# A change to a kernel

A Trainium2 kernel in Tile for eight cores. Each change is traced through the code before it is run; then its result is given, and at the end why.

## The inputs

From the reference program:

~~~python
D_MODEL = 1024
BATCH = 1
SEQ = 512
DEPTH = 2
GRID_W = 64
CTX_LEN = 256
HEAD_DIM = 64
MIX_W = D_MODEL
POOL_W = MIX_W // 4
POOL_WINDOWS = (2, 4, 8, 16)
POOL_GW = POOL_W // len(POOL_WINDOWS)
ATT_W = MIX_W // 2
ATT_HEADS = ATT_W // HEAD_DIM
ATT_KV_HEADS = max(1, ATT_HEADS // 4)
ATT_GROUP = ATT_HEADS // ATT_KV_HEADS
ATT_KV_W = ATT_KV_HEADS * HEAD_DIM
WINDOW = 128
ATT_BLOCK = 128
HG_VW = MIX_W - POOL_W - ATT_W
HG_HEADS = HG_VW // HEAD_DIM
HG_DK = HEAD_DIM
HG_DV = HEAD_DIM
HG_KW = HG_HEADS * HG_DK
HG_CHUNK = 64
IN_SIZES = (POOL_W, ATT_W, ATT_KV_W, ATT_KV_W, HG_KW, HG_KW, HG_KW, HG_VW, HG_VW)
IN_W = sum(IN_SIZES)
D_FF = 4 * D_MODEL
ROPE_BASE = 10000.0
EPS = 1e-6
NEG_BIG = -1e30
kernel_name = "hybrid_pool_swa_hgrn2_prefix_dit"
_drawn_inputs = setup_float32
def setup_float32(seed: int = 0) -> dict:
    key = jax.random.key(0)
    ks = jax.random.split(key, 20)
    nrm = lambda k, shape, s: jax.random.normal(k, shape, jnp.float32) * s
    return {
        'x': nrm(ks[0], (BATCH, SEQ, D_MODEL), 1.0),
        'c': nrm(ks[1], (BATCH, D_MODEL), 1.0),
        'ctx': nrm(ks[2], (BATCH, CTX_LEN, D_MODEL), 1.0),
        'c_ctx': nrm(ks[3], (D_MODEL,), 1.0),
        'w_ada': nrm(ks[4], (DEPTH, D_MODEL, 6 * D_MODEL), D_MODEL ** -0.5),
        'b_ada': nrm(ks[5], (DEPTH, 6 * D_MODEL), 0.02),
        'norm1_w': 1.0 + nrm(ks[6], (DEPTH, D_MODEL), 0.1),
        'w_in': nrm(ks[7], (DEPTH, D_MODEL, IN_W), D_MODEL ** -0.5),
        'pool_w': nrm(ks[8], (DEPTH, len(POOL_WINDOWS), POOL_GW, POOL_GW), POOL_GW ** -0.5),
        'pool_scale': 1.0 + nrm(ks[9], (DEPTH, POOL_W), 0.1),
        'attn_sink': nrm(ks[10], (DEPTH, ATT_HEADS), 0.5),
        'hg_lower': nrm(ks[11], (DEPTH, 2, HG_KW), 0.5),
        'hg_norm_w': 1.0 + nrm(ks[12], (DEPTH, HG_DV), 0.1),
        'w_out': nrm(ks[13], (DEPTH, MIX_W, D_MODEL), MIX_W ** -0.5),
        'norm2_w': 1.0 + nrm(ks[14], (DEPTH, D_MODEL), 0.1),
        'w_mlp1': nrm(ks[15], (DEPTH, D_MODEL, D_FF), D_MODEL ** -0.5),
        'w_mlp2': nrm(ks[16], (DEPTH, D_FF, D_MODEL), D_FF ** -0.5),
        'final_norm_w': 1.0 + nrm(ks[17], (D_MODEL,), 0.1),
    }
def setup_float32(seed=0):
    import zlib
    import numpy as np
    out = dict(_drawn_inputs(seed))
    spreads = {}
    factors = {'attn_sink': 8.0, 'hg_lower': 8.0}
    for name, (base, spread) in spreads.items():
        noise = np.random.default_rng([zlib.crc32(name.encode()), seed]).standard_normal(out[name].shape)
        drawn = base * np.exp(spread * noise) if base else spread * noise
        out[name] = __import__('jax').numpy.asarray(drawn.astype(out[name].dtype))
    for name, factor in factors.items():
        out[name] = (out[name] * factor).astype(out[name].dtype)
    return out
def setup_inputs():
    return {k: jnp.asarray(v).astype(jnp.bfloat16) for k, v in setup_float32(0).items()}
~~~

## The kernel

This version passes the check below. Parts that the changes do not touch are left out, as marked.

~~~python
from concourse import mybir, bass
import numpy as np
import ml_dtypes
AF = mybir.ActivationFunctionType
ALU = mybir.AluOpType
AX = mybir.AxisListType
BF = mybir.dt.bfloat16
F32 = mybir.dt.float32
U16 = mybir.dt.uint16
G8 = [list(range(8))]
ALL = ("core_a", "core_b", "hbm")
EPS = 1e-6
CH = 32
BIG = 1e36
def input_shard_spec():
    return {
        "x": (None, ALL, None),
        "ctx": (None, ALL, None),
        "w_ada": (None, None, ALL),
        "b_ada": (None, ALL),
        "w_mlp1": (None, None, ALL),
        "w_mlp2": (None, ALL, None),
        "attn_sink": (None, ALL),
        "hg_lower": (None, None, ("core_a", "core_b")),
        "pool_scale": (None, ALL),
    }
# ... lines 27 to 78 left out
def _mask_consts():
    s = np.arange(128)[:, None]
    t = np.arange(128)[None, :]
    same = s // CH == t // CH
    return np.stack([same & (s <= t), same & (s >= t)], 1).astype(np.uint16).reshape(128, 256)
# ... lines 84 to 99 left out
def kernel(tc, ins, outs):
    nc = tc.nc
    act, dve, pool_e, pe = nc.scalar, nc.vector, nc.gpsimd, nc.tensor
    pid = nc.sync.partition_id()
    track = {"on": False}
    class Seq:
        def __init__(self, eng, key):
            self.eng, self.key = eng, key
        def __getattr__(self, name):
            f = getattr(self.eng, name)
            def call(*a, **k):
                r = f(*a, **k)
                if track["on"]:
                    prev = track.get(self.key)
                    if prev is not None:
                        tc.add_manual_dep(r.ins, prev.ins.name, mybir.DependencyInfo(mybir.DependencyClass.NoSync, mybir.DependencyReason.SCHED_ONLY), reason="order")
                    track[self.key] = r
                return r
            return call
    act, dve, pe = Seq(nc.scalar, "act"), Seq(nc.vector, "dve"), Seq(nc.tensor, "pe")
    act.preload_act_table_set("natural_log_exp_and_others")
    with tc.sbuf_pool(name="sb", bufs=1) as sb, tc.psum_pool(name="ps", bufs=1) as ps:
        cnt = [0]
        inlayer = [None]
        def T(shape, dt=BF, name="t", tag=None, bufs=None):
            cnt[0] += 1
            if tag is None:
                if inlayer[0] is None:
                    tag = "%s_%d" % (name, cnt[0])
                else:
                    base = name if name != "t" else "%s_%s_%s" % (name, "x".join(map(str, shape)), "f" if dt == F32 else "b")
                    n = inlayer[0].get(base, 0)
                    inlayer[0][base] = n + 1
                    tag = "%s_%d" % (base, n)
            return sb.tile(shape, dt, name=tag if inlayer[0] is None else "%s_%d" % (name, cnt[0]), tag=tag, bufs=bufs)
        def P1():
            return ps.tile([128, 512], F32, name="p1", tag="p1", bufs=2)
        def PT1():
            return ps.tile([128, 512], F32, name="pt", tag="pt", bufs=1)
        def PJ():
            return ps.tile([128, 512], F32, name="pj", tag="pj", bufs=2)
        def P2():
            return ps.tile([128, 1024], F32, name="p2", tag="p2", bufs=1)
        junk = ps.tile([128, 512], F32, name="junk", tag="junk", bufs=1)
        def dep(a, b):
            tc.add_manual_dep(a.ins, b.ins.name, mybir.DependencyInfo(mybir.DependencyClass.Sync, mybir.DependencyReason.DATA), reason="paced")
        def fill(n):
            for _ in range(n):
                pe.matmul(junk[:], lhsT=ident, rhs=cb[:, 0:512], start=True, stop=True)
        def warm(n, after, src=None):
            if track["on"]:
                return
            with tc.high_priority(offset=-3000):
                for _ in range(n):
                    r = cb[:, 0:512] if src is None else src
                    m = pe.matmul(junk[:, 0:r.shape[1]], lhsT=ident, rhs=r, start=True, stop=True)
                    dep(m, after)
        gate_inst = [None]
        def ld(out, in_):
            i = nc.sync.dma_start(out=out, in_=in_)
            if gate_inst[0] is not None:
                dep(i, gate_inst[0])
        wada0 = T([128, 8, 768], name="wada", tag="wada")
        def ld_wada(w, l, j):
            ld(w[:, :, j * 256:(j + 1) * 256], ins["w_ada"][l, :, j * 256:(j + 1) * 256].rearrange("(k p) c -> p k c", p=128))
# ... lines 165 to 179 left out
        def C(n):
            return cb[:, off[n][0]:off[n][0] + off[n][1]]
# ... lines 182 to 186 left out
        VT = T([128, 44], F32)
        def load_ada1():
            w = T([128, 8, 768], name="wada", tag="wada")
            for j in range(3):
                ld_wada(w, 1, j)
            wada.append(w)
        Wqk, Wn, Wg, Wo, W1, W2 = [], [], [], [], [], []
        sinkT, plw, vecs_in = [], [], []
        def col(l, o, n):
            return ins["w_in"][l][:, bass.ds(o, n)].rearrange("(k p) c -> p k c", p=128)
        def load_qk(l):
            a = T([128, 8, 128], name="wqk", tag="wqk")
            ld(a[:, :, 0:64], col(l, pid * 64 + 256, 64))
            ld(a[:, :, 64:128], col(l, (pid // 4) * 64 + 768, 64))
            Wqk.append(a)
        def load_in(l):
            wi = ins["w_in"][l]
            if l == 1:
                load_qk(l)
            b = T([128, 8, 352], name="wn", tag="wn")
            for i, (o, n) in enumerate(((1024, 64), (1280, 64), (1536, 64))):
                ld(b[:, :, i * 64:(i + 1) * 64], col(l, (pid // 2) * 64 + o, 64))
            ld(b[:, :, 192:224], col(l, pid * 32 + 1792, 32))
            ld(b[:, :, 224:288], col(l, (pid // 4) * 64 + 896, 64))
            ld(b[:, :, 288:352], col(l, (pid // 2) * 64, 64))
            Wn.append(b)
        def load_g(l):
# ... lines 214 to 229 left out
            plw.append(pw)
        def prep(l, after):
            sc, h = vecs_in[l]
            f = sinkT[l][0]
            dep(dve.tensor_copy(f[0:32, 2:3], sc[:]), after)
            dep(dve.tensor_copy(f[:, 3:4], h[:]), after)
        def load_out(l):
            o = T([128, 8, 1024], name="wo", tag="wo")
            wo = ins["w_out"][l]
            ld(o[0:64], wo[256:768, :].rearrange("(r p) c -> p r c", p=64))
            ld(o[64:96], wo[768:1024, :].rearrange("(r p) c -> p r c", p=32))
            ld(o[96:128], wo[0:256, :].rearrange("(r p) c -> p r c", p=32))
            Wo.append(o)
        def load_mlp(l):
            a = T([128, 8, 512], name="w1", tag="w1")
            ld(a[:], ins["w_mlp1"][l].rearrange("(k p) c -> p k c", p=128))
            b = T([128, 4, 1024], name="w2", tag="w2")
            ld(b[:], ins["w_mlp2"][l].rearrange("(k p) c -> p k c", p=128))
            W1.append(a), W2.append(b)
# ... lines 249 to 255 left out
        def load_consts():
            ld(cb[:], cb_d[:, :])
            ld(cf[:], cf_d[:, :])
            ld(mk[:].rearrange("p a b -> p (a b)"), mk_d[:, :])
            ld(bd[:].rearrange("p a b -> p (a b)"), bd_d[bass.ds(pid // 2, 1), :, :].rearrange("g p f -> (g p) f"))
            ld(hl[:].rearrange("p a b c -> p (a b c)"), ins["hg_lower"][:, :, :].rearrange("a b c -> (a b c)")[None, :].to_broadcast([128, 256]))
        load_qk(0)
        ld_wada(wada0, 0, 2)
        AT = T([128, 2, 6, 128], name="AT")
# ... lines 265 to 273 left out
        with tc.collective(replica_groups=G8, shared_outs=shared, sems=28) as cc:
            sems = list(cc.sems)
            def bcast(dst, src, **kw):
                s = sems.pop()
                inc = cc.remote_dma_broadcast_einops(dst, src, remote_sem=s, **kw)
                return lambda: cc.wait_inc(s, inc, acquire=[dst])
            def AG(dst, src):
                return bcast(dst, src, repeat="R p f -> S p R f")
            def AGT2(dst, src):
                ws = [bcast(dst[:, 4 * i:4 * i + 4].rearrange("p k (r t) -> p k r t", r=8), src[:, 4 * i:4 * i + 4], repeat="R p k t -> S p k R t") for i in range(2)]
                return lambda: [w() for w in ws]
            def AGT(dst, src):
                return bcast(dst[:].rearrange("p k (r t) -> p k r t", r=8), src[:], repeat="R p k t -> S p k R t")
            def sigm(r, z, tmp):
                act.activation(tmp, z, AF.Exp, scale=-1.0)
                act.activation(tmp, tmp, AF.Ln, bias=1.0)
                act.activation(r, tmp, AF.Exp, scale=-1.0)
# ... lines 291 to 293 left out
            def silu_c():
                vp = P1()
                pe.matmul(vp[:, 0:16], lhsT=Vc[:], rhs=ident[0:16, 0:16], start=True, stop=True)
                dve.tensor_scalar(cz[:], vp[:, 0:16], -43.0, None, ALU.max)
                sigm(ct[:], cz[:], ct[:])
                dve.tensor_tensor(sil[:].rearrange("p a b -> p (a b)"), cz[:], ct[:], ALU.mult)
            def vecs():
                vp = P1()
                pe.matmul(vp[:, 0:44], lhsT=Vn[:], rhs=ident[0:44, 0:44], start=True, stop=True)
                dve.tensor_copy(VT[:], vp[:, 0:44])
            bT = [VT[:, 0:6], VT[:, 6:12]]
            nw = [[VT[:, 12 + 8 * l:20 + 8 * l], VT[:, 28 + 8 * l:36 + 8 * l]] for l in range(2)]
            def ada_mm(l, p, js, after=None):
                for j in js:
                    for k in range(8):
                        m = pe.matmul(p[:, j * 2:(j + 1) * 2], lhsT=wada[l][:, k, j * 128:(j + 1) * 128], rhs=sil[:, :, k], start=(k == 0), stop=(k == 7))
                        if after is not None:
                            dep(m, after)
            def ada(l, p=None):
                if p is None:
                    p = P1()
                    ada_mm(l, p, range(6))
                m = T([128, 6, 2], name="mT")
                r = dve.tensor_tensor(m[:], p[:, 0:12].rearrange("p (j c) -> p j c", c=2), bT[l][:, :, None].to_broadcast([128, 6, 2]), ALU.add)
                w = AG(mallT[l][:], m[:].rearrange("p j c -> p (j c)"))
                return w, r
            def ada_post(l):
                m = mallT[l][:].rearrange("p r (j c) -> p (r j) c", c=2)
                r = {}
                for i in range(2):
                    A = T([128, 8, 2], F32)
                    B = T([128, 8, 2], F32)
                    dve.scalar_tensor_tensor(A[:], m[:, (3 * i + 1) * 8:(3 * i + 2) * 8, :], 1.0, nw[l][i][:, :, None].to_broadcast([128, 8, 2]), ALU.add, ALU.mult)
                    dve.tensor_copy(B[:], m[:, 3 * i * 8:(3 * i + 1) * 8, :])
                    r["A%d" % i], r["B%d" % i] = A, B
                return r
            def ada_gate(l, r, i, after=None):
                m = mallT[l][:].rearrange("p r (j c) -> p (r j) c", c=2)
                sec = m[:, (3 * i + 2) * 8:(3 * i + 3) * 8, :]
                gm = T([128, 8, 96], name="gm", tag="gm")
                pool_e.tensor_copy(gm[:, :, 0:64], sec[:, :, 0:1].to_broadcast([128, 8, 64]))
                pool_e.tensor_copy(gm[:, :, 64:96], sec[:, :, 1:2].to_broadcast([128, 8, 32]))
                g = T([96, 1024], name="gate", tag="gate%d" % (i * (1 + l)))
                for hf in range(2):
                    p = PJ()
                    for k in range(4):
                        m = pe.matmul(p[0:96, k * 128:(k + 1) * 128], lhsT=gm[:, hf * 4 + k, :], rhs=ident, start=True, stop=True)
                        if after is not None:
                            dep(m, after)
                    act.copy(g[:, hf * 512:(hf + 1) * 512], p[0:96])
                r["G%d" % i] = g
# ... lines 345 to 351 left out
            def diag_rstd(a, b):
                act.activation(st[a:b, 5:6], st[a:b, 4:5], AF.Ln, bias=epst[a:b])
                act.activation(st[a:b, 6:7], st[a:b, 5:6], AF.Exp, scale=-0.5)
                act.activation(dg[a:b, a:b], ident[a:b, a:b], AF.Identity, scale=st[a:b, 6:7])
            def rstd_fin(a, b, n=3):
                dve.reduce_sum(st[a:b, 4:5], st[a:b, 0:n], axis=AX.X)
                diag_rstd(a, b)
            def modL(dst, A, B):
                px, py = PJ(), PJ()
                h = T([128, 8, 64], name="hown")
                at = {0: (px, 0), 1: (px, 1), 4: (px, 2), 5: (px, 3), 2: (py, 0), 3: (py, 1), 6: (py, 2), 7: (py, 3)}
                for k in range(8):
                    t, o = at[k]
                    m = pe.matmul(t[:, o * 64:(o + 1) * 64], lhsT=xn[0:64, k * 128:(k + 1) * 128], rhs=dg[0:64, 0:64], start=True, stop=True)
                warm(6, m)
                ws = []
                for i in range(2):
                    for k in range(4 * i, 4 * i + 4):
                        t, o = at[k]
                        src = t[:, o * 64:(o + 1) * 64]
                        if t is px:
                            dve.tensor_scalar(h[:, k], src, A[:, k, 0:1], B[:, k, 0:1], ALU.mult, ALU.add)
                        else:
                            act.activation(h[:, k], src, AF.Identity, scale=A[:, k, 0:1], bias=B[:, k, 0:1])
                    ws.append(bcast(dst[:, 4 * i:4 * i + 4].rearrange("p k (r t) -> p k r t", r=8), h[:, 4 * i:4 * i + 4], repeat="R p k t -> S p k R t"))
                return h, lambda: [w() for w in ws]
            def modT(a, b, A, B, c, after=None):
# ... lines 379 to 381 left out
                for k in range(8):
                    m = pe.matmul(p[:, k * n:(k + 1) * n], lhsT=(xb if A is None else xn)[a:b, k * 128:(k + 1) * 128], rhs=dg[a:b, a:b], start=True, stop=True)
                    if after is not None:
                        dep(m, after)
# ... lines 386 to 395 left out
            CHK = ((0, 512), (512, 768), (768, 1024))
            def resid(p, a, b, G, last=False, chk=CHK, after=None):
                for i, (c0, c1) in enumerate(chk):
                    cs = slice(c0, c1)
                    ty = T([96, 512], F32, name="ty", tag="ty%d" % (i % 2))
                    tv = ty[a:b, 0:c1 - c0]
                    ti = dve.tensor_tensor(tv, p[i], G[a:b, cs], ALU.mult)
                    if after is not None:
                        dep(ti, after)
                    dve.tensor_tensor(xr[a:b, cs], xr[a:b, cs], tv, ALU.add)
                    if not last:
                        pool_e.tensor_copy(xn[a:b, cs], xr[a:b, cs])
                    act.activation(tv, xr[a:b, cs], AF.Square, scale=1.0 / 32, accum_out=st[a:b, i:i + 1])
# ... lines 409 to 424 left out
            mods = [ada_post(0), None]
            md = mods[0]
            wl()
            def modk(x, k, c):
                if k % 3 == 2 and c == 0:
                    return act.activation(x, x, AF.Identity, scale=md["A0"][:, k, c:c + 1], bias=md["B0"][:, k, c:c + 1])
                return dve.tensor_scalar(x, x, md["A0"][:, k, c:c + 1], md["B0"][:, k, c:c + 1], ALU.mult, ALU.add)
            for k in range(8):
                mi = modk(hTl[0][:, k, :], k, 0)
# ... lines 434 to 439 left out
            for k in range(8):
                mcs.append(modk(hTc[0][:, k, :], k, 1))
            own_l = T([128, 8, 64])
            own_c = T([128, 8, 32])
            for o, rw, c in ((own_l, raw_l, 0), (own_c, raw_c, 1)):
                n = 64 if c == 0 else 32
                pool_e.tensor_tensor(o[:], rw[:], md["A0"][:, :, c:c + 1].to_broadcast([128, 8, n]), ALU.mult)
                pool_e.tensor_tensor(o[:], o[:], md["B0"][:, :, c:c + 1].to_broadcast([128, 8, n]), ALU.add)
            def qk_lat(l):
                qkl = P1()
                for k in range(8):
                    mm = pe.matmul(qkl[:], lhsT=Wqk[l][:, k, :], rhs=hTl[0][:, k, :], start=(k == 0), stop=(k == 7))
                    if k == 0:
                        gate_inst[0] = mm
                sv, inlayer[0] = inlayer[0], None
                if l == 0:
                    load_out(0)
                load_mlp(l)
                if l == 0:
                    load_ada1()
                gate_inst[0] = None
                inlayer[0] = sv
                qb = T([128, 512], name="qb")
                qbi = act.copy(qb[:], qkl[:])
                rp = P1()
                pe.matmul(rp[:], lhsT=C("rot"), rhs=qb[:], start=True, stop=True)
                t1 = T([128, 512])
                t2 = T([128, 512])
                dve.tensor_tensor(t1[:], qb[:], C("cos"), ALU.mult)
                dve.tensor_tensor(t2[:], rp[:], C("sin"), ALU.mult)
                qT = T([64, 512], name="qT")
                kT = T([64, 512], name="kT")
                dve.tensor_tensor(qT[:], t1[0:64], t2[0:64], ALU.add)
                kTi = dve.tensor_tensor(kT[:], t1[64:128], t2[64:128], ALU.add)
                return qT, kT, kTi, mm
            def lower_bound(after):
                lb = T([128, 2, 64], F32, name="lb", tag="lb")
                oml = T([128, 2, 64], F32, name="oml", tag="oml")
                dep(dve.tensor_tensor(lb[:], hl[:, 1], hl[:, 0], ALU.subtract), after)
                dve.tensor_scalar(lb[:], lb[:], -43.0, None, ALU.max)
                sigm(lb[:], lb[:], oml[:])
                dve.tensor_scalar(oml[:], lb[:], -1.0, 1.0, ALU.mult, ALU.add)
                return lb, oml
            nextl = {}
            for l in range(2):
                inlayer[0] = nextl
                nextl = {}
                ctxq = l == 0
                nt = 96 if ctxq else 64
                md = mods[l]
                def gates(l=l, md=md, nt=nt, ctxq=ctxq):
                    gp = PJ()
                    for m in range(2):
                        for k in range(8):
                            pe.matmul(gp[:, m * 96:m * 96 + 64], lhsT=Wg[l][:, k, m * 128:(m + 1) * 128], rhs=own_l[:, k, :], start=(k == 0), stop=(k == 7))
                        if ctxq:
                            for k in range(8):
                                pe.matmul(gp[:, m * 96 + 64:m * 96 + 96], lhsT=Wg[l][:, k, m * 128:(m + 1) * 128], rhs=own_c[:, k, :], start=(k == 0), stop=(k == 7))
                    gz = T([128, 2, nt], F32, name="gz")
                    gr = T([128, 2, nt], F32, name="gr")
                    gs = T([128, 8, nt], name="gs")
                    dve.tensor_scalar(gz[:], gp[:, 0:192].rearrange("p (m t) -> p m t", m=2)[:, :, 0:nt], -43.0, None, ALU.max)
                    sigm(gr[:], gz[:], gr[:])
                    dve.scalar_tensor_tensor(gz[:], gz[:], sinkT[l][0][:, 3:4], gr[:], ALU.mult, ALU.mult)
                    for r in range(8):
                        q = (r % 4) * 32
                        pool_e.tensor_copy(gs[64:96, r, :], gz[q:q + 32, r // 4, :])
                    return gs
                if l == 1:
                    gs = gs_next
                HL, HC = hTl[0], hTc[0]
                qT, kT, kTi, qmm = qk_next if l == 1 else qk_lat(0)
                zc = T([128, 6, 192], F32, name="zc", tag="x8")
                nat = T([128, 6, 160], name="nat")
                def proj_tile(ti):
                    p = PJ()[:]
                    for k in range(8):
                        if ti < 2:
                            lh = HC[:, k, ti * 128:(ti + 1) * 128]
                        else:
                            lh = HL[:, k, (ti - 2) * 128:(ti - 1) * 128]
                        pe.matmul(p[:, 0:352], lhsT=lh, rhs=Wn[l][:, k, :], start=(k == 0), stop=(k == 7))
                    dve.tensor_scalar(zc[:, ti, :], p[:, 0:192], -43.0, None, ALU.max)
                    act.copy(nat[:, ti, :], p[:, 192:352])
                sg = T([128, 6, 192], F32, name="sg", tag="x4b")
                tmp = T([128, 6, 192], F32, name="tmp", tag="x4c")
                hq = T([128, 6, 64], name="hq")
                kk = T([128, 6, 128], name="kk")
                qt = T([128, 6, 2, 64], name="qt")
                kt = T([128, 6, 2, 64], name="kt")
                vb = T([128, 6, 4, 32], name="vb")
                ZT = T([128, 6, 2, 128], name="ZT")
                Hs = T([128, 48], F32, name="Hs")
                U = T([128, 32, 24], F32, name="U", tag="x2")
# ... lines 534 to 537 left out
                rslot = {0: 0, 1: 16, 2: 8}
                last_k = [None]
                def hg_group(g, mcs=()):
                    sl = slice(2 * g, 2 * g + 2)
                    nw = 2 if l == 0 or g == 0 else 0
                    act.activation(tmp[:, sl], zc[:, sl], AF.Exp, scale=-1.0)
                    act.activation(tmp[:, sl], tmp[:, sl], AF.Ln, bias=1.0)
# ... lines 545 to 548 left out
                        gsrc = tmp[:, sl, 64:192]
                    else:
                        fv = sg[:, sl, 64:192]
                        bc = lambda a: a[:].rearrange("p a b -> p (a b)")[:, None, :].to_broadcast([128, 2, 128])
                        dve.tensor_tensor(fv, fv, bc(oml), ALU.mult)
                        dve.tensor_tensor(fv, fv, bc(lb), ALU.add)
                        pool_e.tensor_scalar(kk[:, sl], fv, -1.0, 1.0, ALU.mult, ALU.add)
                        act.activation(gg[:, sl], fv, AF.Ln)
                        gsrc = gg[:, sl]
                    pool_e.tensor_tensor(vb[:, sl], nat[:, sl, None, 0:32].to_broadcast([128, 2, 4, 32]), C("vmask").rearrange("p (c v) -> p c v", c=4)[:, None, :, :].to_broadcast([128, 2, 4, 32]), ALU.mult)
                    yield
                    ep = P1()
                    epv = ep[:, 0:256].rearrange("p (d t c) -> p d t c", d=2, t=2)
                    for d in range(2):
                        pe.matmul(ep[:, d * 128:(d + 1) * 128], lhsT=cf[:, d * 128:(d + 1) * 128], rhs=gsrc[:, :, d * 64:(d + 1) * 64], start=True, stop=True)
                    for i in range(2):
                        pe.matmul(ep[:, 256 + i * 8:256 + (i + 1) * 8], lhsT=gsrc[:, i, :], rhs=cf[:, 256:264], start=True, stop=True)
                    yield
                    eq = T([128, 2, 2, 64], F32, name="eq", tag="eq", bufs=2)
                    ek = T([128, 2, 2, 64], F32, name="ek", tag="ek", bufs=2)
                    act.activation(ek[:], epv.rearrange("p d t c -> p t d c"), AF.Exp, scale=-gsgn)
                    act.activation(eq[:], epv.rearrange("p d t c -> p t d c"), AF.Exp, scale=gsgn)
                    ki = dve.scalar_tensor_tensor(kt[:, sl].rearrange("p t d c -> p (t d c)"), ek[:].rearrange("p t d c -> p (t d c)"), BIG, kk[:, sl].rearrange("p t c -> p (t c)"), ALU.min, ALU.mult)
                    warm(nw, ki)
                    last_k[0] = ki
                    dv = [ki]
                    for d in range(2):
                        dv.append(dve.scalar_tensor_tensor(qt[:, sl, d, :], eq[:, :, d, :], BIG, hq[:, sl, :], ALU.min, ALU.mult))
                    rs_ = rslot[g]
                    dv.append(dve.tensor_copy(Hs[0:64, 16 * g:16 * g + 16], ep[0:64, 256:272]))
                    dve.tensor_copy(Hs[64:128, 2 * rs_:2 * rs_ + 16], ep[64:128, 256:272][:, ::-1])
                    if mcs:
                        for d in dv:
                            dep(d, mcs[7])
                    yield
                    up = P1()
                    for i in range(2):
                        pe.matmul(up[:, i * 128:(i + 1) * 128], lhsT=kt[:, 2 * g + i].rearrange("p d c -> p (d c)"), rhs=vb[:, 2 * g + i].rearrange("p c v -> p (c v)"), start=True, stop=True)
                    inner = ctxq or g > 0
                    if inner:
                        zp = PJ()
                        for i in range(2):
                            pe.matmul(zp[:, i * 256:i * 256 + 128], lhsT=qt[:, 2 * g + i].rearrange("p d c -> p (d c)"), rhs=ident, start=True, stop=True)
                            pe.matmul(zp[:, i * 256 + 128:i * 256 + 256], lhsT=kt[:, 2 * g + i].rearrange("p d c -> p (d c)"), rhs=ident, start=True, stop=True)
                    yield
                    uv = up[:, 0:256].rearrange("p (c v) -> p v c", v=32)
                    act.copy(U[0:64, :, 8 * g:8 * g + 8], uv[0:64])
                    act.copy(U[64:128, :, rs_:rs_ + 8], uv[64:128][:, :, ::-1])
                    if inner:
                        act.copy(ZT[:, sl].rearrange("p t a b -> p (t a b)"), zp[:])
                        yield
                        aps = [PJ(), P1()]
                        for i in range(2):
                            for d in range(2):
                                r = slice(d * 64, d * 64 + 64)
                                pe.matmul(aps[d][:, i * 128:(i + 1) * 128], lhsT=ZT[r, 2 * g + i, 1, :], rhs=ZT[r, 2 * g + i, 0, :], start=True, stop=True)
                        yield
                        for d in range(2):
                            dve.copy_predicated(AT[:, d, sl], mk[:, None, d, :].to_broadcast([128, 2, 128]), aps[d][:, 0:256].rearrange("p (t s) -> p t s", t=2))
                def qk_ctx():
                    qkc = PT1()
                    for k in range(8):
                        pe.matmul(qkc[:, 0:256], lhsT=Wqk[l][:, k, :], rhs=HC[:, k, :], start=(k == 0), stop=(k == 7))
                    kcT = T([64, 256], name="kcT")
                    dve.tensor_copy(kcT[:], qkc[64:128, 0:256])
                    qcT = None
                    if ctxq:
                        qcT = T([64, 256], name="qcT")
                        dve.tensor_scalar(qcT[:], qkc[0:64, 0:256], 0.125, None, ALU.mult)
                    return kcT, qcT
                msrc = T([128, 8, nt], name="msrc")
                hm = T([128, 8], F32)
                last_av = [None]
                sinkf, sinkb = sinkT[l]
                def att(i, qsrc, blocks, dst):
                    n = len(blocks)
                    w_ = n * 128
                    sp = P2() if n > 2 else PJ()
                    for j, (ka, m, va) in enumerate(blocks):
                        o = sp[:, j * 128:(j + 1) * 128]
                        pe.matmul(o, lhsT=qsrc, rhs=ka, start=True, stop=m is None)
                        if m is not None:
                            pe.matmul(o, lhsT=ident, rhs=m, start=False, stop=True)
                    pe.matmul(sp[:, w_:w_ + 1], lhsT=C("avg"), rhs=sinkb[:], start=True, stop=True)
                    yield
                    dve.reduce_max(hm[:, i:i + 1], sp[:, 0:w_ + 1], axis=AX.X, negate=True)
                    den = T([128, 2], F32)
                    PW = T([128, 648], name="PW", tag="PW", bufs=3)
                    PT_ = T([128, 640], name="PT", tag="PT", bufs=2)
                    act.activation(PW[:, 0:w_ + 1], sp[:, 0:w_ + 1], AF.Exp, bias=hm[:, i:i + 1], accum_out=den[:, 0:1])
                    yield
                    dve.reciprocal(den[:, 1:2], den[:, 0:1])
                    dve.tensor_scalar(PW[:, 0:w_], PW[:, 0:w_], den[:, 1:2], None, ALU.mult)
                    yield
                    tp = PT1() if n > 2 else sp
                    tb = tp[:, 0:n * 64].bitcast(BF)
                    for j in range(n):
                        pe.transpose(tb[:, j * 128:(j + 1) * 128], PW[:, j * 128:(j + 1) * 128], ident)
                    yield
                    if i in (1, 2, 3, 5):
                        act.copy(PT_[:, 0:w_], tb[:, 0:w_])
                    else:
                        dve.tensor_copy(PT_[:, 0:w_], tb[:, 0:w_])
                    yield
                    for j, (ka, m, va) in enumerate(blocks):
                        vm = pe.matmul(tp[0:64, 384:512], lhsT=va, rhs=PT_[:, j * 128:(j + 1) * 128], start=(j == 0), stop=(j == n - 1))
                    last_av[0] = vm
                    yield
                    dve.tensor_copy(dst, tp[0:64, 384:512].rearrange("p (s t) -> p s t", t=dst.shape[2]))
                def att_lat(t):
                    bl = list(cblk)
                    if t > 0:
                        bl.append((kT[:, (t - 1) * 128:t * 128], C("mprev"), nat[:, 2 + t - 1, 32:96]))
                    bl.append((kT[:, t * 128:(t + 1) * 128], None, nat[:, 2 + t, 32:96]))
                    if t < 3:
                        bl.append((kT[:, (t + 1) * 128:(t + 2) * 128], C("mnext"), nat[:, 2 + t + 1, 32:96]))
                    return att(t, qT[:, t * 128:(t + 1) * 128], bl, msrc[0:64, 2 * t:2 * t + 2, 0:64])
                def att_ctx(t):
                    return att(4 + t, qcT[:, t * 128:(t + 1) * 128], cblk, msrc[0:64, 4 * t:4 * t + 4, 64:96])
                def hg_out(tiles, cs):
                    op = P1()
                    for n, ti in enumerate(tiles):
                        o = op[0:32, n * 128:(n + 1) * 128]
                        va = nat[:, ti, 0:32]
                        pe.matmul(o, lhsT=va, rhs=AT[:, 0, ti, :], start=True, stop=False)
                        pe.matmul(o, lhsT=va, rhs=AT[:, 1, ti, :], start=False, stop=False)
                        for c in range(4):
                            pe.matmul(op[0:32, n * 128 + c * 32:n * 128 + (c + 1) * 32], lhsT=ST[:, ti * 4 + c, :], rhs=ZT[:, ti, 0, c * 32:(c + 1) * 32], start=False, stop=(c == 3))
                    yield
                    act.copy(msrc[64:96, :, cs], op[0:32, 0:len(tiles) * 128].rearrange("p (s t) -> p s t", s=8))
                def pool_mix(tiles, cs):
                    dp = P1()
                    last = len(tiles) - 1
                    N = len(tiles) * 128
                    for n, ti in enumerate(tiles):
                        o = dp[0:64, n * 128:(n + 1) * 128]
                        dk = 1 if n == 0 else (2 if n == last else 0)
                        seq = [(ti, dk)]
                        if n > 0:
                            seq.append((ti - 1, 3))
                        if n < last:
                            seq.append((ti + 1, 4))
                        for i, (s, k) in enumerate(seq):
                            pe.matmul(o, lhsT=nat[:, s, 96:160], rhs=bd[:, k, :], start=(i == 0), stop=(i == len(seq) - 1))
                    dT = T([64, N])
                    act.copy(dT[:], dp[0:64, 0:N])
                    yield
                    yp = P1()
                    pe.matmul(yp[0:32, 0:N], lhsT=plw[l][:], rhs=dT[:], start=True, stop=True)
                    yield
                    dve.tensor_scalar(msrc[96:128, :, cs], yp[0:32, 0:N].rearrange("p (s t) -> p s t", s=8), sinkf[0:32, 2:3], None, ALU.mult)
                if l == 1:
                    wc = ctx_in(qmm)
                for ti in range(2, 6):
                    proj_tile(ti)
                h = [hg_group(0), hg_group(1, () if l else mcs), hg_group(2)]
                for _ in range(3):
                    next(h[1])
                next(h[2])
                if l == 1:
                    wc()
                track.update(on=True, act=None, dve=None, pe=None)
                kcT, qcT = qk_ctx()
                cblk = [(kcT[:, j * 128:(j + 1) * 128], None, nat[:, j, 32:96]) for j in range(2)]
                run = {"h%d" % i: h[i] for i in range(3)}
                run.update({"a%d" % t: att_lat(t) for t in range(4)})
                run["o"] = hg_out(range(2, 6), slice(0, 64))
                run["m"] = pool_mix(range(2, 6), slice(0, 64))
                if ctxq:
                    run.update({"c%d" % t: att_ctx(t) for t in range(2)})
                    run["u"] = hg_out(range(2), slice(64, 96))
                    run["n"] = pool_mix(range(2), slice(64, 96))
                order = (
                    "p0 a0 a0 h2 p1 a0 a0 h2 a0 a1 h1 a1 a0 h0 f2 h0 a0 h1 a1 a2 "
                    "f2 h0 a1 a2 h0 h0 a1 h1 F h2 a2 a1 h1 h2 a1 a3 f2 a2 a2 a3 "
                    "S h2 a2 g c0 a2 h2 a3 T a3 c0 a3 o f2 a3 o a3 m c0 c1 "
                    "c0 c1 c0 c1 c0 m c1 c0 m c1 h0 c1 h0 c1 u n u n n x0 "
                    "x1 "
                    if l == 0 else
                    "p0 a0 a0 h2 p1 a0 a0 h2 a0 a1 h1 a1 a0 h0 f2 h0 a0 h1 a1 a2 "
                    "f2 h0 a1 a2 h0 h0 a1 h1 F h2 a2 a1 h1 h2 a1 a3 f2 a2 a2 a3 "
                    "S h2 a2 f2 a2 h2 a3 T a3 f2 a3 m o a3 o m a3 m x0 "
                )
                for tok in order.split():
                    if tok in run:
                        next(run[tok], None)
                    elif tok[0] == "f":
                        fill(int(tok[1:]))
                    elif tok[0] == "p":
                        proj_tile(int(tok[1:]))
                    elif tok == "g":
                        track["on"] = False
                        prep(l, last_k[0])
                        gs = gates()
                        track["on"] = True
                    elif tok[0] == "x":
                        track["on"] = False
                        ada_gate(l, md, int(tok[1:]), last_av[0])
                        track["on"] = True
                    elif tok == "F":
                        Fs = T([128, 24], F32)
                        pool_e.memset(Fs[:], -1e4 * gsgn)
                        dve.tensor_tensor(Fs[:, 0:23], Hs[:, 1:47:2], Hs[:, 2:48:2], ALU.add)
                        FF = T([128, 32, 24], F32, name="FF", tag="x4")
                        act.activation(FF[:], Fs[:, None, :].to_broadcast([128, 32, 24]), AF.Exp, scale=gsgn)
                    elif tok == "S":
                        S0 = T([128, 32, 24])
                        dve.tensor_tensor_scan(S0[:].rearrange("p v c -> p (v c)"), U[:].rearrange("p v c -> p (v c)"), FF[:].rearrange("p v c -> p (v c)"), 0.0, ALU.add, ALU.mult)
                    elif tok == "T":
                        ST = T([128, 24, 32])
                        pool_e.memset(ST[:, 0:8], 0.0)
                        dve.tensor_copy(ST[0:64, 1:24].rearrange("p c v -> p v c"), S0[0:64, :, 0:23])
                        pool_e.tensor_copy(ST[64:128, 0:7].rearrange("p c v -> p v c"), S0[64:128, :, 0:7][:, :, ::-1])
                        dve.tensor_copy(ST[64:128, 8:24].rearrange("p c v -> p v c"), S0[64:128, :, 7:23][:, :, ::-1])
                for gen in run.values():
                    assert next(gen, 0) == 0
                track["on"] = False
                wm = bcast(mix[l][:], msrc[:], rearrange="R P S F -> S P R F")
                if l == 0:
                    sv, inlayer[0] = inlayer[0], None
                    load_in(1)
                    load_g(1)
                    inlayer[0] = sv
                wm()
                if l == 1:
                    fnw = T([64, 1024], name="fnw", tag="x4")
                    ld(fnw[:], ins["final_norm_w"][:][None, :].to_broadcast([64, 1024]))
                MX = mix[l]
                h8 = slice(64, 96)
                sq = T([128, 8, nt], name="sq", tag="x4c")
                warm(3, dve.tensor_tensor(sq[h8], MX[h8], MX[h8], ALU.mult))
                mp = P1()
                sqv = sq[h8].rearrange("p (h e) t -> p h e t", e=2)
                for e in range(2):
                    pe.matmul(mp[h8, 0:4 * nt], lhsT=C("ones64")[h8], rhs=sqv[:, :, e, :], start=(e == 0), stop=(e == 1))
                rs = T([128, 4, nt], F32, name="rs")
                act.activation(rs[h8], mp[h8, 0:4 * nt].rearrange("p (h t) -> p h t", h=4), AF.Ln, bias=epst[h8])
                rb = T([128, 4, nt], name="rb")
                warm(2, act.activation(rb[h8], rs[h8], AF.Exp, scale=-0.5))
                g4 = gs[h8].rearrange("p (h e) t -> p h e t", e=2)
                mg = T([128, 8, nt], name="mg")
                dve.tensor_tensor(mg[h8], MX[h8], gs[h8], ALU.mult)
                dve.tensor_tensor(MX[h8].rearrange("p (h e) t -> p h e t", e=2), mg[h8].rearrange("p (h e) t -> p h e t", e=2), rb[h8, :, None, :].to_broadcast([32, 4, 2, nt]), ALU.mult)
                yp = []
                for (c0, c1), pt_ in zip(CHK, (P1(), P1(), PT1())):
                    yp.append(pt_[0:nt, 0:c1 - c0])
                    for r in range(8):
                        last_wo = pe.matmul(yp[-1], lhsT=MX[:, r, :], rhs=Wo[l][:, r, c0:c1], start=(r == 0), stop=(r == 7))
                warm(8, last_wo)
                if l == 1:
                    ada_gate(l, md, 1, last_wo)
                resid(yp, 0, nt, md["G0"])
                rstd_fin(0, nt)
                own2, wl = modL(hTl[1], md["A1"], md["B1"])
                if ctxq:
                    own2c = modT(64, 96, md["A1"], md["B1"], 1)
                    wc = AGT(hTc[1], own2c)
                    ap1 = PT1()
                    ada_mm(1, ap1, range(6), last_wo)
                    w, _ = ada(1, ap1)
                    w()
                    mods[1] = ada_post(1)
                def mlp1(H, n, nsl):
                    N = 8 * n
                    hid = T([128, 4, nsl, 8, 16], name="hid", tag="x4b" if nsl == 4 else "hidc")
                    pts = [P1(), P1(), PJ(), PJ()] if nsl == 4 else None
                    if nsl == 4:
                        for kh in range(2):
                            for ft in range(4):
                                if kh == 1 and ft == 3:
                                    gate_mm[0] = mm
                                for k in range(4 * kh, 4 * kh + 4):
                                    mm = pe.matmul(pts[ft][:], lhsT=W1[l][:, k, ft * 128:(ft + 1) * 128], rhs=H[:, k, :], start=(k == 0), stop=(k == 7))
# ... lines 822 to 825 left out
                    for ft in range(4):
                        if nsl == 4:
                            p = pts[ft][:]
                        else:
                            p = PJ()[:, 0:N]
                            for k in range(8):
                                pe.matmul(p, lhsT=W1[l][:, k, ft * 128:(ft + 1) * 128], rhs=H[:, k, :], start=(k == 0), stop=(k == 7))
# ... lines 833 to 837 left out
                def mlp2(hid, nsl, dst):
                    src = T([128, nsl, 1024], name="rssrc", tag="x8" if nsl == 4 else "x4")
                    ws = []
                    for t in range(nsl):
                        pp = P2() if nsl == 2 else None
                        for hf in range(2):
                            p = (PJ() if hf else P1())[:] if nsl == 4 else pp[:, hf * 512:(hf + 1) * 512]
                            for ft in range(4):
                                pe.matmul(p, lhsT=hid[:, ft, t].rearrange("p r a -> p (r a)"), rhs=W2[l][:, ft, hf * 512:(hf + 1) * 512], start=(ft == 0), stop=(ft == 3))
# ... lines 847 to 854 left out
                    return ws
                def rs_add(ws, dst, a, b, G, last=False, after=None):
                    n = b - a
                    chk = CHK if a == 0 else ((0, 512), (512, 1024))
                    if a == 0:
                        pts = [P1(), P1(), PT1()]
                        p = [pt_[a:b, 0:c1 - c0] for (c0, c1), pt_ in zip(CHK, pts)]
                    else:
                        p2 = P2()
                        p = [p2[a:b, c0:c1] for c0, c1 in chk]
                    for t in range(len(ws)):
                        ws[t]()
                        so = off["sel"][0] + t * 64
                        for i, (c0, c1) in enumerate(chk):
                            pe.matmul(p[i], lhsT=cb[:, so:so + n], rhs=dst[:, t, c0:c1], start=(t == 0), stop=(t == len(ws) - 1))
                    resid(p, a, b, G, last, chk, after)
                    rstd_fin(a, b, len(chk))
                wl()
                hid = mlp1(hTl[1], 64, 4)
                ws = mlp2(hid, 4, rsl[l])
                if ctxq:
                    wc()
                    hidc = mlp1(hTc[1], 32, 2)
                    rs_add(ws, rsl[l], 0, 64, md["G1"])
                    m1 = mods[1]
                    own_l, wl = modL(hTl[0], m1["A0"], m1["B0"])
                    wsc = mlp2(hidc, 2, rsc)
                    prep(1, gate_mm[0])
                    lbs = lower_bound(gate_mm[0])
                    sv, inlayer[0] = inlayer[0], nextl
                    gs_next = gates(1, m1, 64, False)
                    wl()
                    qk_next = qk_lat(1)
                    inlayer[0] = sv
                    def ctx_in(after, rs_add=rs_add, wsc=wsc, G=md["G1"], m1=m1):
                        rs_add(wsc, rsc, 64, 96, G, False, after)
                        own_c = modT(64, 96, m1["A0"], m1["B0"], 1, after)
                        return AGT(hTc[0], own_c)
                else:
                    rs_add(ws, rsl[l], 0, 64, md["G1"], True)
            inlayer[0] = None
            fo = T([128, 512], name="fo")
            for i in range(2):
                cs = slice(i * 512, (i + 1) * 512)
                hsl = slice(i * 64, (i + 1) * 64)
                dve.scalar_tensor_tensor(fo[hsl], xr[0:64, cs], st[0:64, 6:7], fnw[:, cs], ALU.mult, ALU.mult)
                wf = AG(fin[hsl], fo[hsl])
                wf()
                nc.sync.dma_start(out=outs[0][0][:, cs].rearrange("(r p) c -> p r c", p=64), in_=fin[hsl])
~~~

## The check

Each version is built for the chip and then run in the instruction-level simulator with its race detector on. The run must end, and the outputs must be finite and agree with the reference within bounds. A version can fail by a data race, a semaphore race, a deadlock, NaN or inf, wrong values, a read of memory that it has not written, or a refusal by the build. The simulator fills memory that was never written with NaN and refuses most reads of bytes that still belong to an earlier tile. Tile gives a tile its slot at its first write; tiles of one tag take their slots in the order in which the code first writes them, while other ready work may be reordered; a deadlock over slots is found when the kernel is built.

## Change 1, to the kernel above

~~~diff
--- before.py
+++ after.py
@@ -487,14 +487,16 @@
                 ctxq = l == 0
                 nt = 96 if ctxq else 64
                 md = mods[l]
-                def gates(l=l, md=md, nt=nt, ctxq=ctxq):
-                    gp = PJ()
+                gsl = [None]
+                def gates(l=l, md=md, nt=nt, ctxq=ctxq, own_l=own_l):
+                    gp = P2() if ctxq else PJ()
                     for m in range(2):
                         for k in range(8):
                             pe.matmul(gp[:, m * 96:m * 96 + 64], lhsT=Wg[l][:, k, m * 128:(m + 1) * 128], rhs=own_l[:, k, :], start=(k == 0), stop=(k == 7))
                         if ctxq:
                             for k in range(8):
                                 pe.matmul(gp[:, m * 96 + 64:m * 96 + 96], lhsT=Wg[l][:, k, m * 128:(m + 1) * 128], rhs=own_c[:, k, :], start=(k == 0), stop=(k == 7))
+                    yield
                     gz = T([128, 2, nt], F32, name="gz")
                     gr = T([128, 2, nt], F32, name="gr")
                     gs = T([128, 8, nt], name="gs")
@@ -504,7 +506,7 @@
                     for r in range(8):
                         q = (r % 4) * 32
                         pool_e.tensor_copy(gs[64:96, r, :], gz[q:q + 32, r // 4, :])
-                    return gs
+                    gsl[0] = gs
                 if l == 1:
                     gs = gs_next
                 HL, HC = hTl[0], hTc[0]
@@ -568,6 +570,7 @@
                     ek = T([128, 2, 2, 64], F32, name="ek", tag="ek", bufs=2)
                     act.activation(ek[:], epv.rearrange("p d t c -> p t d c"), AF.Exp, scale=-gsgn)
                     act.activation(eq[:], epv.rearrange("p d t c -> p t d c"), AF.Exp, scale=gsgn)
+                    yield
                     ki = dve.scalar_tensor_tensor(kt[:, sl].rearrange("p t d c -> p (t d c)"), ek[:].rearrange("p t d c -> p (t d c)"), BIG, kk[:, sl].rearrange("p t c -> p (t c)"), ALU.min, ALU.mult)
                     warm(nw, ki)
                     last_k[0] = ki
@@ -584,17 +587,23 @@
                     up = P1()
                     for i in range(2):
                         pe.matmul(up[:, i * 128:(i + 1) * 128], lhsT=kt[:, 2 * g + i].rearrange("p d c -> p (d c)"), rhs=vb[:, 2 * g + i].rearrange("p c v -> p (c v)"), start=True, stop=True)
-                    inner = ctxq or g > 0
-                    if inner:
+                    def zmm():
                         zp = PJ()
                         for i in range(2):
                             pe.matmul(zp[:, i * 256:i * 256 + 128], lhsT=qt[:, 2 * g + i].rearrange("p d c -> p (d c)"), rhs=ident, start=True, stop=True)
                             pe.matmul(zp[:, i * 256 + 128:i * 256 + 256], lhsT=kt[:, 2 * g + i].rearrange("p d c -> p (d c)"), rhs=ident, start=True, stop=True)
+                        return zp
+                    if g > 0:
+                        zp = zmm()
                     yield
                     uv = up[:, 0:256].rearrange("p (c v) -> p v c", v=32)
                     act.copy(U[0:64, :, 8 * g:8 * g + 8], uv[0:64])
                     act.copy(U[64:128, :, rs_:rs_ + 8], uv[64:128][:, :, ::-1])
-                    if inner:
+                    if ctxq or g > 0:
+                        if g == 0:
+                            yield
+                            zp = zmm()
+                        yield
                         act.copy(ZT[:, sl].rearrange("p t a b -> p (t a b)"), zp[:])
                         yield
                         aps = [PJ(), P1()]
@@ -645,7 +654,7 @@
                     for j in range(n):
                         pe.transpose(tb[:, j * 128:(j + 1) * 128], PW[:, j * 128:(j + 1) * 128], ident)
                     yield
-                    if i in (1, 2, 3, 5):
+                    if i in (1, 3, 5):
                         act.copy(PT_[:, 0:w_], tb[:, 0:w_])
                     else:
                         dve.tensor_copy(PT_[:, 0:w_], tb[:, 0:w_])
@@ -702,7 +711,7 @@
                 for ti in range(2, 6):
                     proj_tile(ti)
                 h = [hg_group(0), hg_group(1, () if l else mcs), hg_group(2)]
-                for _ in range(3):
+                for _ in range(4):
                     next(h[1])
                 next(h[2])
                 if l == 1:
@@ -718,16 +727,19 @@
                     run.update({"c%d" % t: att_ctx(t) for t in range(2)})
                     run["u"] = hg_out(range(2), slice(64, 96))
                     run["n"] = pool_mix(range(2), slice(64, 96))
+                    prep(l, last_k[0])
+                    run["g"] = gates()
                 order = (
-                    "p0 a0 a0 h2 p1 a0 a0 h2 a0 a1 h1 a1 a0 h0 f2 h0 a0 h1 a1 a2 "
-                    "f2 h0 a1 a2 h0 h0 a1 h1 F h2 a2 a1 h1 h2 a1 a3 f2 a2 a2 a3 "
-                    "S h2 a2 g c0 a2 h2 a3 T a3 c0 a3 o f2 a3 o a3 m c0 c1 "
-                    "c0 c1 c0 c1 c0 m c1 c0 m c1 h0 c1 h0 c1 u n u n n x0 "
-                    "x1 "
+                    "p0 a0 a0 h2 h2 a0 h2 p1 a0 a1 a0 h0 h1 a1 a0 h0 f1 a0 a1 h0 "
+                    "h1 h0 h1 a2 c0 a1 h0 h0 h1 a2 h1 a1 c0 a2 h2 a3 a1 f1 a2 h2 "
+                    "F a3 c0 a2 a1 S h2 c0 c0 a2 g c0 h2 a3 a3 a3 T a2 c0 c1 "
+                    "h2 m m a3 c1 o o a3 h0 c1 m c1 c1 g h0 c1 h0 h0 c1 u "
+                    "u n n n x0 "
                     if l == 0 else
-                    "p0 a0 a0 h2 p1 a0 a0 h2 a0 a1 h1 a1 a0 h0 f2 h0 a0 h1 a1 a2 "
-                    "f2 h0 a1 a2 h0 h0 a1 h1 F h2 a2 a1 h1 h2 a1 a3 f2 a2 a2 a3 "
-                    "S h2 a2 f2 a2 h2 a3 T a3 f2 a3 m o a3 o m a3 m x0 "
+                    "p0 a0 a0 h2 h2 a0 h2 p1 a0 a1 a0 h0 h1 a1 a0 f2 h0 a0 a1 h0 "
+                    "h1 h0 h1 a2 f1 a1 h0 h0 h1 a2 h1 a1 a2 h2 a3 a1 f1 a2 h2 F "
+                    "a3 a2 a1 S h2 a2 f2 h2 a3 a3 a3 T a2 h2 m m a3 o o a3 "
+                    "m x0 "
                 )
                 for tok in order.split():
                     if tok in run:
@@ -736,11 +748,6 @@
                         fill(int(tok[1:]))
                     elif tok[0] == "p":
                         proj_tile(int(tok[1:]))
-                    elif tok == "g":
-                        track["on"] = False
-                        prep(l, last_k[0])
-                        gs = gates()
-                        track["on"] = True
                     elif tok[0] == "x":
                         track["on"] = False
                         ada_gate(l, md, int(tok[1:]), last_av[0])
@@ -763,6 +770,8 @@
                 for gen in run.values():
                     assert next(gen, 0) == 0
                 track["on"] = False
+                if l == 0:
+                    gs = gsl[0]
                 wm = bcast(mix[l][:], msrc[:], rearrange="R P S F -> S P R F")
                 if l == 0:
                     sv, inlayer[0] = inlayer[0], None
@@ -795,8 +804,7 @@
                     for r in range(8):
                         last_wo = pe.matmul(yp[-1], lhsT=MX[:, r, :], rhs=Wo[l][:, r, c0:c1], start=(r == 0), stop=(r == 7))
                 warm(8, last_wo)
-                if l == 1:
-                    ada_gate(l, md, 1, last_wo)
+                ada_gate(l, md, 1, last_wo)
                 resid(yp, 0, nt, md["G0"])
                 rstd_fin(0, nt)
                 own2, wl = modL(hTl[1], md["A1"], md["B1"])
@@ -882,7 +890,9 @@
                     prep(1, gate_mm[0])
                     lbs = lower_bound(gate_mm[0])
                     sv, inlayer[0] = inlayer[0], nextl
-                    gs_next = gates(1, m1, 64, False)
+                    for _ in gates(1, m1, 64, False, own_l):
+                        pass
+                    gs_next = gsl[0]
                     wl()
                     qk_next = qk_lat(1)
                     inlayer[0] = sv
~~~

### Trace

1. The hunks, in order.
 - `gates` becomes a generator. It takes `P2()` when `ctxq`, else `PJ()`, yields after its matmuls, and leaves its result in `gsl[0]`.
 - `hg_group` yields once more after the two `Exp` activations.
 - `zmm()` builds `zp` (tag "pj") early for g > 0 and two segments later for g == 0, with yields added.
 - `att` moves the `PT_` copy of i = 2 from ACT to DVE.
 - `h[1]` is advanced four times instead of three.
 - `prep` runs before the token loop, and `run["g"]` is added.
 - Both `order` strings are rewritten.
 - The `g` token branch goes, `gs = gsl[0]` is set after the loop, and `ada_gate(l, md, 1, last_wo)` runs in both layers.
 - `gs_next` is taken by draining `gates(1, m1, 64, False, own_l)`.

2. Does `gates` deliver its tile? In layer 0, `g` occurs twice (third and fourth lines of the string). The first call stops after the matmuls, and the second reads `gp` and sets `gsl[0]`. `gs = gsl[0]` follows the loop. The prefetch for layer 1 drains the generator through the same list and reads `gsl[0]` at once. `own_l=own_l` binds before `own_l` is reassigned, and the prefetch passes the new one. `prep` has already written `sinkT[l][0][:, 3:4]`, which the second segment reads. These names all have writers before their reads.

3. Does the fourth `next(h[1])` keep the old starting point? Segments are now: 1 sigmoid part, 2 `ep`, 3 `ek`/`eq`, 4 `ki`, `qt`, `Hs`. Four calls end where three ended before, and `last_k[0]` is set before `prep(l, last_k[0])`. That place closes.

4. Order rules while `track` is on. Each call on `act`, `dve` or `pe` adds `tc.add_manual_dep(r.ins, prev.ins.name, ...)`, so each engine runs its instructions in code order. A PSUM slot passes to the next tile only when every access of the earlier tile is done. Every `order` string must therefore keep the "p1" (2), "pj" (2), "pt" (1) and "p2" (1) slots free of cycles.

5. Tag "pj", layer 0.
 - `c0` holds one slot from its first segment (second line, token 5) to its seventh (third line, token 19).
 - Beside it come h1's `aps` pair, then `zp2`, released at h2 segment 7 (third line, token 7), then h2's `aps[0]` at token 13.
 - `c1` starts at token 20, when `c0` is finished, with `aps[0]` of h2 still live until fourth line, token 1.
 - Later h0's `zp` and `aps[0]` sit beside `c1`.

 There are never more than two at once.

6. Tags "p1" and "p2".
 - `ep2` ends with h2 segment 4, first line. `up1` and `ep0` overlap as two. `up0`, `aps[1]` and `up2` follow one after another.
 - "p2" goes a0, a1, a2, a3, then `gp` at the first `g`. Each earlier `reduce_max` and `Exp` comes before the next first write: a1 segment 2 is first line, token 14, against a2 segment 1 at second line, token 4; a3 segment 2 is third line, token 2, against `g` at token 11.

 Neither tag forms a cycle.

7. Do the data for `F`, `S`, `u` arrive in time? `Hs` is complete after segment 4 of h1, h2 and h0 (second line, token 2), and `F` is third line, token 1. `U` is complete after h2 segment 6 (second line, token 20), before `S`. h0's `ZT` and `AT` come from its segments 8 and 10, before `u`. These reads follow their writers.

8. Tag "pt", one slot: `return ps.tile([128, 512], F32, name="pt", tag="pt", bufs=1)`. In `att` with more than two blocks, `tp = PT1() if n > 2 else sp`. Segment 4 is the transposes into `tb`, the first write; 5 the copy to `PT_`; 6 the `va` matmuls; 7 `dve.tensor_copy(dst, tp[0:64, 384:512]...)`, the last access. So each latent tile holds the slot from its fourth token to its seventh.
 - a0: tokens 2, 3, 6, 9, 11, 15, 18 of the first line. It releases the slot at token 18.
 - a1: first line 10, 14, 19; second line 6, 12, 17; third line 5. Its fourth is second line, token 6, after a0's seventh. That hand-over is clean.
 - a2: second line 4, 10, 14, 19; third line 4, 10, 18. Its fourth is second line, token 19.

9. Is a1 finished when a2's fourth begins? No: a1's seventh is third line, token 5, so a2's transposes wait for a DVE copy that is later in the code. Lateness alone is not a cycle, so the DVE order before a1's seventh must be checked. The string there reads `F a3 c0 a2 a1`. The `a2` just before `a1` is a2's fifth segment.

10. On which engine is a2's fifth? After the change the test is `if i in (1, 3, 5)`, so i = 2 takes `dve.tensor_copy(PT_[:, 0:w_], tb[:, 0:w_])`. This makes:
 - a2 segment 4 (PE transposes) needs the "pt" slot, hence a1 segment 7 (DVE).
 - a1 segment 7 depends, by the `Seq` edge, on the DVE instruction just before it, a2 segment 5.
 - a2 segment 5 reads `tb`, so it depends on a2 segment 4.

 That is a closed ring. No reordering helps, because the manual edge fixes the DVE order and the slot cannot be free without a1's last read.

11. Could another slot or tile break the ring? The block counts are 4 for a0 and 5 for a1 and a2, so `n > 2` holds and both use "pt". Nothing in the diff changes `bufs=1`. The old string had a1's seventh (second line, token 15) before a2's fourth (token 18), so this is new.

12. The a3 hand-over: a3's fourth (third line, token 15) precedes a2's seventh (token 18), but a3's fifth is on ACT (i = 3), and the DVE work before a2's seventh (a3's third, the `T` copies) does not need a3's transposes. No ring there. Layer 1's string repeats the a1/a2 pattern: `a1 f1 a2 h2 F a3 a2 a1`, with a2's fourth and fifth both before a1's seventh.

13. Weighing. The gates, `zmm` and slot use on "pj", "p1" and "p2" close. The ring among a2's transposes, a2's DVE copy and a1's last DVE copy exists on every schedule, already in layer 0, and is met when the scheduler allocates slots in the build. The expected outcome is a deadlock over the single "pt" slot, before any value is computed.

Verdict before the run: it deadlocks (chance of passing: 4 in 100).

### Result

The version deadlocked.

~~~text
concourse.bass_interp.DeadlockException: Deadlock detected!
Tile t_203_1734 (needed by I-1735, InstMemset from kernel.py::766) is waiting for a slot of tag 't_128x24x32_b_0' of pool 'sb' (bufs=1); all of that tag's slots are held by t_97_701.
Tile wg_855 (needed by I-856, InstDMACopy from kernel.py::159) is waiting for a slot of tag 'wg' (without tag= or offset=, a tile's tag is its name) of pool 'sb' (bufs=1); all of that tag's slots are held by wg_253.
Tile gm_120_920 (needed by I-921, InstTensorCopy from kernel.py::334) is waiting for a slot of tag 'gm' of pool 'sb' (bufs=1); all of that tag's slots are held by gm_106_828.
Tile pt_619 (needed by I-620, InstMatmult from kernel.py::111) is waiting for a slot of tag 'pt' (without tag= or offset=, a tile's tag is its name) of pool 'ps' (bufs=1); all of that tag's slots are held by pt_566.
If the tiles on a line above must be live at the same time, raise bufs= for their tag or give some of them another tag.
Core 0, ins I-621, InstMatmult from kernel.py::111 deadlocked waiting for instruction I-620, InstMatmult from kernel.py::111 to start in instruction I-621
Core 0, ins I-622, InstMatmult from kernel.py::111 deadlocked waiting for instruction I-620, InstMatmult from kernel.py::111 to start in instruction I-622
Core 0, ins I-624, InstMatmult from kernel.py::111 deadlocked waiting for instruction I-622, InstMatmult from kernels/tile_own_e
~~~

## Trying a fix

Steps 9 to 12 found it: pt_619, wanted by I-620, is a2's tile, and pt_566 is a1's. In both `order` strings `a1` must come before the `a2` beside it, so that a1's last read precedes a2's DVE copy; the moved copy stays.

~~~diff
--- before.py
+++ after.py
@@ -733,5 +733,5 @@
                     "p0 a0 a0 h2 h2 a0 h2 p1 a0 a1 a0 h0 h1 a1 a0 h0 f1 a0 a1 h0 "
                     "h1 h0 h1 a2 c0 a1 h0 h0 h1 a2 h1 a1 c0 a2 h2 a3 a1 f1 a2 h2 "
-                    "F a3 c0 a2 a1 S h2 c0 c0 a2 g c0 h2 a3 a3 a3 T a2 c0 c1 "
+                    "F a3 c0 a1 a2 S h2 c0 c0 a2 g c0 h2 a3 a3 a3 T a2 c0 c1 "
                     "h2 m m a3 c1 o o a3 h0 c1 m c1 c1 g h0 c1 h0 h0 c1 u "
                     "u n n n x0 "
@@ -739,5 +739,5 @@
                     "p0 a0 a0 h2 h2 a0 h2 p1 a0 a1 a0 h0 h1 a1 a0 f2 h0 a0 a1 h0 "
                     "h1 h0 h1 a2 f1 a1 h0 h0 h1 a2 h1 a1 a2 h2 a3 a1 f1 a2 h2 F "
-                    "a3 a2 a1 S h2 a2 f2 h2 a3 a3 a3 T a2 h2 m m a3 o o a3 "
+                    "a3 a1 a2 S h2 a2 f2 h2 a3 a3 a3 T a2 h2 m m a3 o o a3 "
                     "m x0 "
                 )
~~~

With the swap, a1's last read follows only DVE work whose matmuls precede a2's transposes, so the slot comes free and the transposes start. Token counts are unchanged, and a2's sixth segment still follows its fifth. The hand-over from a2 to a3 stays free of a ring, because a3's copy is on ACT. The "pj", "p1", "p2", "PW" and "PT" hand-overs recount clean. A second fault, hidden in a left-out line or in the added `ada_gate`, is the remaining risk. Chance of passing: 88 in 100.

The patched version passed the check.

The run confirms that the swap in both `order` strings clears the deadlock; it was not run on a chip. The patch cures the fault and keeps the DVE copy. It gives up only issuing a2's copy before a1's last one. The cause's "must come before" is too strong: by the code, ACT for i = 2 would break the ring too. Neither string was tested alone, so layer 1's swap is not proven necessary.

## Why change 1 failed

The rule comes from `bufs=1` on a tag, plus the `Seq` edge from each call to the previous call on its engine. The last access of the tile that holds the slot may not be chained behind an instruction that needs the next tile of that tag. Before the change two things kept this: tile 1's seventh segment preceded tile 2's fourth, and tile 2's copy was on ACT.

On a chip. The build stops while the instructions are being ordered, so no program exists and nothing reaches a chip.

The trace in hindsight. The forecast was right, by the real cause. Steps 8 to 10 decided it: the segment-by-segment count of the "pt" slot, then the engine of a2's fifth segment. Recounting layer 0's string gives the same tokens for a0, a1, a2 and a3.

Step 5 is false in "h1's `aps` pair" as holders of "pj": `aps = [PJ(), P1()]` puts only `aps[0]` there. Its count of two still holds.

The first result settles the deadlock and fits step 13's place for it, slot allocation during the build. Layer 1's string does hold the pattern that step 12 quotes. It is likely also fatal, but no run had it by itself.

In the patched version a2's transposes still stand before a1's last read in the code, and so still wait for it. The pass bears out step 9: such lateness alone is not a cycle. Steps 3, 5, 6 and 7 assume that the left-out lines of `hg_group` hold no yield.

To carry over. When a hand-written issue order is chained per engine, check for each tag that the last access which must free a slot is not chained behind an instruction that needs the tile waiting for that slot. Recheck this when a copy moves to another engine or a segment moves in the order.
